# A change to a kernel

A Trainium2 kernel in raw Bass. Each change is traced through the code before it is run; then its result is given, and at the end why.

## The inputs

From the reference program:

~~~python
D_MODEL = 2048
BATCH = 1
SEQ = 256
DEPTH = 1
HEAD_DIM = 128
MOBA_HEADS = 8
MOBA_BLOCK = 256
MOBA_TOPK = 3
DSA_HEADS = 8
IDX_HEADS = 16
IDX_DIM = 64
DSA_TOPK_MAX = 256
D_FF = 4 * D_MODEL
ROPE_THETA = 10000.0
Q_CHUNK = 32
RMS_EPS = 1e-6
MOBA_W = MOBA_HEADS * HEAD_DIM
DSA_W = DSA_HEADS * HEAD_DIM
IN_SIZES = (3 * MOBA_W, 3 * DSA_W, IDX_HEADS * IDX_DIM, IDX_DIM, IDX_HEADS, D_MODEL, D_MODEL)
D_IN = 3 * MOBA_W + 3 * DSA_W + IDX_HEADS * IDX_DIM + IDX_DIM + IDX_HEADS + 2 * D_MODEL
MIX_WIDTH = D_MODEL
DSWA_HEADS = (MIX_WIDTH // 2) // HEAD_DIM
DSWA_CONFIGS = ((128, 1), (512, 4), (2048, 16))
ROT_DIM = HEAD_DIM // 4
ROPE_THETA_2 = 500000.0
MLA_HEADS = (MIX_WIDTH // 2) // HEAD_DIM
Q_LORA_RANK = 512
KV_LORA_RANK = 512
QK_NOPE_DIM = 128
QK_ROPE_DIM = 64
V_HEAD_DIM = 128
D_FF_2 = 4 * D_MODEL
Q_BLOCK = 128
NORM_EPS = 1e-6
NEG_INF = -1e30
A_WIDTH = DSWA_HEADS * HEAD_DIM
IN_COLS = 3 * A_WIDTH + Q_LORA_RANK + KV_LORA_RANK + QK_ROPE_DIM
def setup_inputs(seed=0):
    out = dict(first_inputs(seed))
    for name, value in second_inputs(seed + 1).items():
        if name != "x":
            out[name + "_2"] = value
    return out
def setup_inputs(seed=0):
    import zlib
    import numpy as np
    out = dict(_drawn_inputs(seed))
    spreads = {}
    factors = {'g_pre_mix': 2.67,
     'g_post_mix': 4.01,
     'g_pre_ffn': 6.216,
     'g_post_ffn': 5.18,
     'q_latent_norm_2': 8.0,
     'kv_latent_norm_2': 2.726,
     'norm_attn_post_2': 4.732,
     'norm_mlp_pre_2': 4.114,
     'norm_mlp_post_2': 4.998}
    for name, (base, spread) in spreads.items():
        noise = np.random.default_rng([zlib.crc32(name.encode()), seed]).standard_normal(out[name].shape)
        drawn = base * np.exp(spread * noise) if base else spread * noise
        out[name] = __import__('jax').numpy.asarray(drawn.astype(out[name].dtype))
    for name, factor in factors.items():
        out[name] = (out[name] * factor).astype(out[name].dtype)
    return out
~~~

## The kernel

This version passes the check below. Parts that the changes do not touch are left out, as marked.

~~~python
from collections import deque
from contextlib import ExitStack
import numpy as np
import concourse.bass as bass
from concourse import mybir
ALU = mybir.AluOpType
ACT = mybir.ActivationFunctionType
F32 = mybir.dt.float32
F32R = mybir.dt.float32r
I32 = mybir.dt.int32
AX_X = mybir.AxisListType.X
D = 2048
# ... lines 13 to 17 left out
SCALE = 128.0 ** -0.5
MLA_SCALE = 192.0 ** -0.5
# ... lines 20 to 28 left out
C_ID, C_COS, C_SIN, C_ICOS, C_ISIN, C_FREQ, C_N = 0, 128, 256, 512, 576, 704, 752
# ... lines 30 to 48 left out
X_TILES = [(k, min(2, k1 - k)) for k0, k1 in zip(PHASES, PHASES[1:]) for k in range(k0, k1, 2)]
# ... lines 50 to 59 left out
def slab_chunks(name):
    _, _, width, k0, k1 = SLABS[name]
# ... lines 62 to 64 left out
    pieces = [list(range(k, min(k + per, k1))) for k in range(k0, k1, per)]
    return [pieces[i:i + 2] for i in range(0, len(pieces), 2)]
def plan():
# ... lines 68 to 93 left out
    ada = [("a", c, j) for c in (3 * D, 3 * D + 1024, 2 * D, 2 * D + 1024, 4 * D, 4 * D + 1024) for j in range(8)]
# ... lines 95 to 101 left out
    kind, name, i = event
# ... lines 103 to 105 left out
        k0, k1 = PHASES[name:name + 2]
# ... lines 107 to 117 left out
        free = [i for i in last if i < RAW or n < until[5 if i >= 5 else 3]]
# ... lines 119 to 123 left out
class Signal:
    counting = True
    def __init__(self, sem):
        self.sem, self.n, self.at = sem, 0, {}
    def tick(self, *keys):
        self.n += 1
        for k in keys:
            assert self.at.get(k, self.n) == self.n, k
            self.at[k] = self.n
        return self.sem, 1
    def __call__(self, key):
        return self.sem, 1 if Signal.counting else self.at[key]
class Tally:
    def op(self, *args, **kw):
        return self
    matmul = transpose = activation = op
    tensor_tensor = tensor_scalar = scalar_tensor_tensor = tensor_copy = tensor_reduce = op
# ... lines 141 to 146 stand in the diff
    def wait_ge(self, sem, value):
        if self.seen.get(sem, 0) < value:
            self.seen[sem] = value
            self.eng.wait_ge(sem, value)
# ... lines 151 to 174 left out
    kind = task[0]
# ... lines 176 to 182 left out
def work_order():
    events = plan()
    items, pieces, parts = [], [], {}
    side, held, pending, tiles = deque(), deque(), [], deque()
    at = {"pos": 0, "ring": 0, "done": None}
    slots = [None] * RING
    def add(*item):
        items.append(item)
    def later(*task):
        side.append([task, 0])
    def steps(k=1):
        while k > 0 and side:
            task, i = side[0]
            if i == segments(task):
                side.popleft()
                continue
            side[0][1] += 1
            add("seg", task, i)
            k -= 1
    def finish(*task):
        while any(t == task for t, _ in side):
            steps(1)
# ... lines 205 to 211 stand in the diff
        if room is None:
            slot, before = at["ring"] % RING, slots[at["ring"] % RING]
            slots[slot] = len(pieces)
            at["ring"] += 1
# ... lines 216 to 222 stand in the diff
    def split(n, room=None):
        if n < len(events) and events[n][0] == "g" and n not in parts:
            for j in range(len(slab_chunks(events[n][1])[events[n][2]])):
                split_piece(n, j, room and room[j])
    def ada(n):
        add("ada", n)
        return [n] if events[n][2] == {"s": 15, "p": 3, "a": 7}[events[n][0]] else []
    def colsum(n):
# ... lines 231 to 239 left out
    def products():
        while held:
            add("product", held.popleft())
    def evac(name, t, b):
# ... lines 244 to 250 left out
    def run(name, rate=1, head=None, tail=None, room=None, begin=0):
        i, total = begin, len(slab_chunks(name))
        width = SLABS[name][2]
        while i < total:
# ... lines 255 to 257 left out
            hooks = {(0, nb - 1): lambda: steps(max(1, rate // 2))}
            many = 1
            if head is not None and i == 0:
                many, hooks = 3, head
            if tail is not None and i == total - 3:
                many, hooks = 3, tail
# ... lines 264 to 295 left out
            else:
                for t in range(2):
                    for b in range(nb):
                        cut, between = hooks.get((t, b, "within"), (0, None))
                        if cut:
                            add("bank", name, ps[:cut], t, b, i == 0, False)
                            between()
# ... lines 303 to 309 stand in the diff
            for m in due:
                colsum(m)
            pending.extend(sums)
            if hooks is head:
                split(nx)
# ... lines 315 to 405 stand in the diff
            for s in range(2):
                if g == 0 and s == 0:
                    after(c, f"{f}u00")
                    if c in LATE:
                        add("spread")
                    add("row", f, 0)
                else:
                    run(f"{f}u{g}{s}")
                if not tall(f"{f}u{g}{s}"):
                    later("gm", f, g, s)
            for s in range(2):
# ... lines 417 to 424 stand in the diff
    def first_sums(*ns):
        for n in ns:
            ada(n)
            add("rowvec", n)
            if n == 0:
                add("xnorm")
# ... lines 431 to 476 left out
    run("ya0")
    later("mix", 0)
    run("ga1")
    finish("mix", 0)
    run("ya1")
    add("row", "mix", 1)
# ... lines 483 to 489 stand in the diff
    later("latents")
    run("kr2")
    run("q2")
    finish("latents")
# ... lines 494 to 501 left out
    run("v2")
    later("attention", "D")
    add("row", "att", 0)
    for s in range(2):
# ... lines 506 to 512 stand in the diff
    add("total2", 3, 1)
    update(3, 1, 0, 4)
# ... lines 515 to 520 stand in the diff
    def sb(name, shape, dt=F32):
        return ctx.enter_context(nc.sbuf_tensor(name, shape, dt))
    def sem(name):
        return ctx.enter_context(nc.semaphore(f"s_{name}"))
# ... lines 525 to 529 left out
    with ExitStack() as early:
        raw += [early.enter_context(nc.sbuf_tensor(f"raw{RAW + i}", [128, 2048], F32)) for i in range(RAW_EARLY)]
    U = sb("U", [128, 16, 2, 256], F32R)
    wh = [sb(f"wh{i}", [128, 1024], F32R) for i in range(RING)]
    wl = [sb(f"wl{i}", [128, 1024], F32R) for i in range(RING)]
# ... lines 535 to 541 stand in the diff
    CAUS = sb("CAUS", [128, 384])
    DB = sb("DB", [128, 384])
    QKT = sb("QKT", [128, 512])
    RT = sb("RT", [128, 512])
    TMP = sb("TMP", [128, 512])
# ... lines 547 to 553 left out
    RS = sb("RS", [128, 8])
# ... lines 555 to 559 left out
    RN = sb("RN", [128, 2])
    bank = [ctx.enter_context(nc.psum_tensor(f"ps{i}", [128, 512], F32)) for i in range(8)]
# ... lines 562 to 567 left out
    colsum, rowvec = signal("colsum"), signal("rowvec")
    hi, evac_a, high, scaled = signal("hi"), signal("evac_a"), signal("high"), signal("scaled")
    copied, expd, root, squared = signal("copied"), signal("expd"), signal("root"), signal("squared")
    silu_exp, xq, sine, tail_sq = signal("silu_exp"), signal("xq"), signal("sine"), signal("tail_sq")
    xnorm_v, affine_v = signal("xnorm_v"), signal("affine_v")
    lo, acc, summed, mods = signal("lo"), signal("acc"), signal("summed"), signal("mods")
    evac_v, halves, roped, stat = signal("evac_v"), signal("halves"), signal("roped"), signal("stat")
    maxed, recip, prob, picked = signal("maxed"), signal("recip"), signal("prob"), signal("picked")
    weighed, silu, angle, product = signal("weighed"), signal("silu"), signal("angle"), signal("product")
    mixed, xnew, rowed, affine = signal("mixed"), signal("xnew"), signal("rowed"), signal("affine")
    diagonal, across, spread = signal("diagonal"), signal("across"), signal("spread")
    idn = CT[:, C_ID:C_ID + 128]
    events, items, pieces = work_order()
# ... lines 581 to 588 left out
    def Mu(u, n, pat=None, **kw):
        v = M[:, u * 1024:(u + n) * 1024]
        return v.rearrange(pat, **kw) if pat else v
    def m2(u):
        return Mu(u, 2, "p (t n) -> p t n", t=2)
    def m4(u):
        return Mu(u, 4, "p (t n) -> p t n", t=2)
# ... lines 596 to 624 left out
        kind = stage(name)
        if kind == "down":
            return b == 0 and (name[:2] == "ob" or name[2] == "0")
        return kind in ("first", "gate", "up") or (kind == "m" and b == 0)
# ... lines 629 to 663 left out
    def att_ready(A):
# ... lines 665 to 668 left out
        if A == "M":
            return [(roped, ("uq", 1)), *in_m("uq0"), *in_m("uq1"), *in_m("ukv0"), *in_m("ukv1")]
        return [(roped, ("q2", 1)), (roped, ("k2", 1)), *in_m("q2"), *in_m("k2"), *in_m("v2")]
# ... lines 672 to 683 stand in the diff
    def cl_scale(c, k):
        if c == 0:
            return AV[:, 3, k:k + 1]
# ... lines 687 to 693 stand in the diff
    def turn_place(task, seg):
        kind = task[0]
        if kind == "turnx":
            k, nk = X_TILES[task[1]]
            return task, 5 + task[1] % 2, k, HT[:, k:k + nk]
# ... lines 699 to 707 left out
        k0, _, j = REST[seg]
        return (*task, seg), 4 + j // 2, k0 + j, HT[:, k0 + j:k0 + j + 2]
    def turn_keys(task, seg):
        kind, k = task[0], turn_place(task, seg)[2]
# ... lines 712 to 720 left out
    def arrived(n):
        i, turn, _ = place[n]
# ... lines 723 to 728 left out
        kind, q, _ = events[n]
        return {"p": 256, "a": 1024}.get(kind) or 256 * (PHASES[q + 1] - PHASES[q])
    def mods_key(n):
        kind, c, _ = events[n]
# ... lines 733 to 735 left out
    def x_part(p, t):
        k, nk = X_TILES[p]
# ... lines 738 to 740 left out
    def sync(e):
        e.dma_start(VT[:, :], vecs).then_inc(vec_in, 16)
        for t in range(2):
            e.dma_start(X[:, t, :], x_in[0, 128 * t:128 * t + 128, :]).then_inc(x_landed[t], 16)
# ... lines 745 to 753 left out
        for t in range(2):
            for half in range(2):
                a = slice(1024 * half, 1024 * half + 1024)
                e.wait_ge(*xnew((3, t, 2 * half + 1)))
                e.dma_start(view[:, t, a], X[:, t, a]).then_inc(stored, 16)
        e.wait_ge(stored, 64)
    def gpsimd(e):
# ... lines 761 to 764 left out
        e.wait_ge(*halves(("o", "B", 7)))
        e.dma_start(DB[:, :], masks[1]).then_inc(ln_in, 16)
        e.wait_ge(*halves(("o", "A", 7)))
        e.dma_start(Mu(4, 2), rows[R_GT1].partition_broadcast(128)).then_inc(row_in[R_GT1], 16)
        for t in range(2):
            for b in range(2):
                e.wait_ge(*evac_v(("ya1", t, b)))
        e.dma_start(Mu(6, 2), rows[R_GPM].partition_broadcast(128)).then_inc(row_in[R_GPM], 16)
# ... lines 773 to 778 stand in the diff
        e.wait_ge(*product(("oa1", 1, 1)))
        e.dma_start(Mu(4, 2), rows[R_NMP].partition_broadcast(128)).then_inc(row_in[R_NMP], 16)
    def tensor(e):
        free = {b: () for b in range(8)}
        def bank_mm(name, ps, t, b, first, last):
# ... lines 784 to 789 left out
            for p in ps:
                H, L = piece_memory(p)
                ks = pieces[p]["ks"]
                for j, k in enumerate(ks):
# ... lines 794 to 798 left out
                    e.wait_ge(*halves(ready))
                    e.wait_ge(*hi(p))
                    e.matmul(o, ah, H[:, c:c + bw], start=k == k0, stop=False)
                    e.matmul(o, al, H[:, c:c + bw], start=False, stop=False)
                    e.wait_ge(*lo(p))
# ... lines 804 to 858 left out
        def column_sums(n):
# ... lines 860 to 888 left out
        def pair(task, seg, src, ready):
            key, b, k, _ = turn_place(task, seg)
            for s, q in free[b]:
                e.wait_ge(*s(q))
            for i in range(2):
                for t in range(2):
                    s, q = ready(t, k + i)
                    e.wait_ge(*s(q))
                    ins = e.transpose(bank[b][:, 256 * i + 128 * t:256 * i + 128 * t + 128], src(t, k + i), idn)
            ins.then_inc(*turned.tick(key))
            if task[0] in ("gm", "mix"):
                free[b] = [(halves, turn_keys(task, seg)[-1])]
            else:
                free[b] = [(scaled, (*task, seg))]
# ... lines 903 to 920 left out
        def turn_mix(task, seg):
            s = task[1]
            pair(task, seg, lambda t, k: m4(8)[:, t, 1024 * s + 128 * k:1024 * s + 128 * k + 128],
                 lambda t, k: (mixed, (s, t, k // 4)))
        def turn_latents(task, seg):
            if seg:
                pair(task, seg, lambda t, k: m2(4)[:, t, 128 * k:128 * k + 128],
# ... lines 928 to 943 stand in the diff
            for s, k in free[7]:
                e.wait_ge(*s(k))
            e.wait_ge(ones_set, 1)
            e.wait_ge(*diagonal(1))
            ins = e.matmul(bank[7][:, 0:256], ONES[:, :], DIAG, start=True, stop=True)
            ins.then_inc(*across.tick("g"))
            free[7] = [(spread, "g")]
        def thin_turned(name, w):
            for s, k in free[7]:
                e.wait_ge(*s(k))
            e.wait_ge(*evac_a((name, 0, 0)))
# ... lines 955 to 995 left out
        def attention(task, seg):
# ... lines 997 to 1048 left out
            if 0 <= h < 8:
# ... lines 1050 to 1059 left out
                if rope_key:
                    for s, k in free[7]:
                        e.wait_ge(*s(k))
                    for t in range(2):
                        ins = e.transpose(bank[7][0:64, 256 + 128 * t:384 + 128 * t], uq(t)[:, h, 128:192], idn)
                    ins.then_inc(*turned.tick(("qr", A, h)))
                    free7.append((copied, ("qr", A, h)))
            if free7:
# ... lines 1068 to 1074 stand in the diff
                thin(*what)
            elif kind == "tile":
                tile(*what)
            elif kind == "colsum":
                column_sums(*what)
# ... lines 1080 to 1089 left out
    def scalar(e):
        tmp = [None]
        ztile = [None] * 4
        def split(p):
            n, before = pieces[p]["n"], pieces[p]["before"]
            H, _ = piece_memory(p)
            c, w = pieces[p]["c"], pieces[p]["w"]
            e.wait_ge(*arrived(n))
            if before is not None:
                e.wait_ge(*gemm(("piece", before)))
            e.activation(H, raw[place[n][0]][:, c:c + w], ACT.Copy).then_inc(*hi.tick(p))
        def x_norm():
# ... lines 1102 to 1111 left out
        def float_out(task, seg, scale, shift):
# ... lines 1113 to 1116 left out
            nk = X_TILES[task[1]][1] if task[0] == "turnx" else 2
            for i in range(nk):
                kw = dict(scale=scale(k + i))
# ... lines 1120 to 1127 left out
        def x_turn(p):
            k, nk = X_TILES[p]
# ... lines 1130 to 1132 left out
            for t in range(2):
                e.activation(x_part(p, t), X[:, t, 128 * k:128 * k + 128 * nk], ACT.Identity,
                             scale=RS[:, t:t + 1]).then_inc(*xq.tick((p, t)))
# ... lines 1136 to 1153 left out
        def turn_const(task, seg):
            key, b, _, d = turn_place(task, seg)
            e.wait_ge(*turned(key))
            e.activation(d[:, :, 0, :], bank[b][:, :].rearrange("p (k n) -> p k n", k=2), ACT.Copy,
                         scale=1.0 if task[0] == "gm" else 0.5).then_inc(*high.tick(key))
        def turn_latents(task, seg):
# ... lines 1160 to 1167 left out
            e.wait_ge(*stat("lat"))
            e.activation(RS[:, 0:4], RS[:, 0:4], ACT.Sqrt).then_inc(*root.tick("lat"))
            e.wait_ge(*stat("rlat"))
            for t in range(2):
                for i in range(2):
                    a = m2(4)[:, t, 512 * i:512 * i + 512]
                    e.activation(a, a, ACT.Identity,
                                 scale=RS[:, 2 * t + i:2 * t + i + 1]).then_inc(*affine.tick(("lat", t, i)))
# ... lines 1176 to 1218 stand in the diff
                e.wait_ge(*xnew((c, t, 3)))
                if t:
                    e.wait_ge(*tail_sq((c, 0, 3)))
                e.activation(Mu(0, 2), X[:, t, :], ACT.Square,
                             accum_out=SS[:, 8 + 4 * t:9 + 4 * t]).then_inc(*tail_sq.tick((c, t, 3)))
            e.wait_ge(*stat(("n", c)))
            e.activation(RN[:, :], RN[:, :], ACT.Sqrt).then_inc(*root.tick(("n", c)))
# ... lines 1226 to 1234 stand in the diff
        def rotary(task, seg):
            if seg in (1, 3):
                dst = M[:, 4384:4480] if seg == 1 else ROT[:, 0:96]
                e.wait_ge(*angle((seg, "clip")))
                e.activation(dst, M[:, 4288:4384], ACT.Sin).then_inc(*sine.tick(seg))
        def ki(task, seg):
# ... lines 1241 to 1243 left out
            for t in range(2):
                p = bank[7][:, 128 * t:128 * t + 80]
                e.activation(KI[:, t, 0:64], p[:, 0:64], ACT.Copy).then_inc(*copied.tick(("ki", t)))
                ins = e.activation(WI[:, t, :], p[:, 64:80], ACT.Copy, scale=IDX_SCALE)
                ins.then_inc(*copied.tick(("thin", "kiwi") if t else ("wi", t)))
        def kr(task, seg):
            if seg == 0:
                e.wait_ge(*turned(("thin", "kr2")))
                e.wait_ge(*stat(("rn", 1)))
                for t in range(2):
                    e.activation(KI[:, t, 0:64], bank[7][:, 128 * t:128 * t + 64], ACT.Identity,
                                 scale=RN[:, t:t + 1]).then_inc(*copied.tick(("thin", "kr2") if t else ("kr2", 0)))
        def index(task, seg):
            if seg == 1:
                e.wait_ge(*turned("ik"))
                e.activation(QKT[:, 256:512], bank[7][:, 0:256], ACT.Copy).then_inc(*copied.tick("ik"))
# ... lines 1260 to 1330 left out
        def evac(name, t, b):
# ... lines 1332 to 1353 left out
            if kind == "gate":
# ... lines 1355 to 1357 left out
                e.activation(m2(6)[:, t, 512 * b:512 * b + 512], p, ACT.Tanh,
                             scale=0.5).then_inc(*evac_a.tick((name, t, b)))
            elif kind == "up":
                dst = m2(2 * int(name[3]))[:, t, 512 * b:512 * b + 512]
                kw = {}
                if late_factor(name):
                    e.wait_ge(*stat(("rn", late_factor(name))))
                    kw = dict(scale=RN[:, t:t + 1])
                e.activation(dst, p, ACT.Relu, **kw).then_inc(*evac_a.tick((name, t, b)))
            elif kind == "down":
                e.activation(y_dst(int(name[-1]), t, b), p, ACT.Copy).then_inc(*evac_a.tick((name, t, b)))
            else:
                kw = {}
                if late_factor(name):
                    e.wait_ge(*stat(("rn", late_factor(name))))
                    kw = dict(scale=RN[:, t:t + 1])
                e.activation(m_dst(name, t, b, bw), p, ACT.Identity if kw else ACT.Copy,
                             **kw).then_inc(*evac_a.tick((name, t, b)))
        def thin(name, ps):
# ... lines 1377 to 1380 left out
            e.activation(PB[0:w, 0:256], bank[0][0:w, 0:256], ACT.Copy).then_inc(*evac_a.tick((name, 0, 0)))
        def tile_out(name, i):
            key, z, d = tile_place(name, i)
            e.wait_ge(*gemm((name, i)))
            if ztile[i % 4] is not None:
                e.wait_ge(*halves(ztile[i % 4]))
            ztile[i % 4] = key
            e.activation(z, bank[i % 4][:, 256:512], ACT.Copy).then_inc(*evac_a.tick((name, i)))
            e.wait_ge(*evac_v((name, i, "u")))
            e.activation(d[:, 0, :], z, ACT.Copy).then_inc(*high.tick(key))
        def mark_tmp(task, seg):
            name = "kr" if task[0] == "kr" else task[1]
            tmp[0] = roped, (name, seg)
        tasks = {"turnx": turn_x, "gm": turn_const, "mix": turn_const, "latents": turn_latents, "rest": turn_rest,
                 "ki": ki, "kr": kr, "index": index, "attention": attention, "rot": rotary, "rope": mark_tmp}
# ... lines 1396 to 1403 stand in the diff
            elif kind == "evac":
                evac(*what)
                if stage(what[0]) == "branch" and what[0][:2] == "ya":
                    tmp[0] = mixed, (int(what[0][2]), what[1], what[2])
            elif kind == "thin":
# ... lines 1409 to 1435 left out
    def vector(e):
        tmp = [None]
        freed = [None]
        def split(p):
            n = pieces[p]["n"]
            H, L = piece_memory(p)
            c, w = pieces[p]["c"], pieces[p]["w"]
            e.wait_ge(*hi(p))
            e.tensor_tensor(L, raw[place[n][0]][:, c:c + w], H.bitcast(F32), ALU.subtract).then_inc(*lo.tick(p))
        def ada(n):
# ... lines 1446 to 1475 left out
        def column_sums(n):
            kind, col, _ = events[n]
# ... lines 1478 to 1499 left out
        def x_norm():
# ... lines 1501 to 1504 left out
        def low_out(task, seg):
            key, _, _, d = turn_place(task, seg)
            nk = X_TILES[task[1]][1] if task[0] == "turnx" else 2
            f = TMP[:, 0:256 * nk].rearrange("p (k n) -> p k n", k=nk)
            e.wait_ge(*high(key))
            e.tensor_tensor(d[:, :, 1, :], f, d[:, :, 0, :].bitcast(F32),
                            ALU.subtract).then_inc(*halves.tick(*turn_keys(task, seg)))
            tmp[0] = halves, turn_keys(task, seg)[-1]
        def x_halves(p):
            key, b, k, d = turn_place(("turnx", p), 0)
            e.wait_ge(*high((key, 1)))
            e.wait_ge(*tmp[0][0](tmp[0][1]))
            for i in range(2):
                f = TMP[:, 256 * i:256 * i + 256]
                e.tensor_scalar(f, bank[b][:, 256 * i:256 * i + 256], AV[:, 1, k + i:k + i + 1], AV[:, 0, k + i:k + i + 1],
                                ALU.mult, ALU.add).then_inc(*affine_v.tick((p, i)))
                e.wait_ge(*affine_v((p, i)))
                e.tensor_tensor(d[:, i, 1, :], f, d[:, i, 0, :].bitcast(F32),
                                ALU.subtract).then_inc(*halves.tick(*turn_keys(key, 0)[2 * i:2 * i + 2]))
            tmp[0] = halves, turn_keys(key, 0)[-1]
        def turn_const(task, seg):
            key, b, _, d = turn_place(task, seg)
            e.wait_ge(*high(key))
            e.scalar_tensor_tensor(d[:, :, 1, :], bank[b][:, :].rearrange("p (k n) -> p k n", k=2),
                                   1.0 if task[0] == "gm" else 0.5, d[:, :, 0, :].bitcast(F32), ALU.mult,
                                   ALU.subtract).then_inc(*halves.tick(*turn_keys(task, seg)))
        def turn_latents(task, seg):
            if seg:
                low_out(task, seg)
                return
            e.wait_ge(*squared(("lat", 1, 1)))
# ... lines 1536 to 1548 stand in the diff
            t, h = seg // (heads // step), step * (seg % (heads // step))
            v = z(t)[:, h:h + step, :]
            f = TMP[:, 0:step * 2 * half].rearrange("p (h d) -> p h d", h=step)
            if tmp[0] is not None:
                e.wait_ge(*tmp[0][0](tmp[0][1]))
            for i in range(2):
                x2 = v[:, :, (1 - i) * half:(2 - i) * half]
                sv = sin(t)[:, i * half:(i + 1) * half].unsqueeze(1).to_broadcast([128, step, half])
                e.tensor_tensor(f[:, :, i * half:(i + 1) * half], x2, sv, ALU.mult).then_inc(*roped.tick((name, seg, i)))
# ... lines 1558 to 1560 left out
            e.tensor_tensor(x1, x1, cv, ALU.mult).then_inc(*roped.tick((name, seg, 2)))
# ... lines 1562 to 1670 left out
                e.tensor_scalar(S, S, SENT, -NEG, ALU.is_equal, ALU.mult).then_inc(*picked.tick("is"))
# ... lines 1672 to 1675 left out
        def attention(task, seg):
            A = task[1]
            step = seg - 2 if A == "M" else seg - 1
            scale = MLA_SCALE if A == "M" else SCALE
# ... lines 1680 to 1723 left out
        def product_of(key):
# ... lines 1725 to 1727 left out
        def evac(name, t, b):
# ... lines 1729 to 1794 left out
        def total(c, t):
            e.wait_ge(*squared((products_of(c)[1], t, 1)))
            e.tensor_reduce(RS[:, 2 + t:3 + t], SS[:, 4 * t:4 * t + 4], AX_X, ALU.add).then_inc(*stat.tick(("sum", c, t)))
            e.wait_ge(*stat(("sum", c, t)))
            mean(RS[:, 4 + t:5 + t], RS[:, 2 + t:3 + t], D, ("tot", c, t))
        def total_end(c, t):
            e.wait_ge(*root(("tot", c, t)))
            e.reciprocal(RS[:, 4 + t:5 + t], RS[:, 4 + t:5 + t]).then_inc(*stat.tick(("ry", c, t)))
        def update(c, t, i):
            a = slice(512 * i, 512 * i + 512)
            e.wait_ge(*stat(("ry", c, t)))
            e.wait_ge(*product((products_of(c)[i // 2], t, i % 2)))
            e.scalar_tensor_tensor(X[:, t, a], m4(UY[c])[:, t, a], RS[:, 4 + t:5 + t], X[:, t, a], ALU.mult,
                                   ALU.add).then_inc(*xnew.tick((c, t, i)))
        def factor(c):
# ... lines 1810 to 1812 left out
            e.reciprocal(RN[:, :], RN[:, :]).then_inc(*stat.tick(("rn", c)))
        def spread_factors():
            e.wait_ge(const_in, 16)
            for t in range(2):
                e.tensor_scalar(DIAG[:, 128 * t:128 * t + 128], idn, RN[:, t:t + 1], None,
                                ALU.mult).then_inc(*diagonal.tick(t))
            e.wait_ge(*across("g"))
            e.tensor_copy(RB, bank[7][:, 0:256]).then_inc(*spread.tick("g"))
        def norm(c, t):
            e.wait_ge(*tail_sq((c, t, 3)))
            e.tensor_reduce(RS[:, 6 + t:7 + t], SS[:, 8 + 4 * t:12 + 4 * t], AX_X, ALU.add).then_inc(*stat.tick(("nsum", c, t)))
            e.wait_ge(*stat(("nsum", c, t)))
# ... lines 1825 to 1842 stand in the diff
        e.wait_ge(*silu_exp("c"))
        e.tensor_scalar(TMP[:, 0:16], TMP[:, 0:16], 1.0, None, ALU.add).then_inc(*silu.tick(0))
        e.wait_ge(*silu(0))
        e.reciprocal(TMP[:, 0:16], TMP[:, 0:16]).then_inc(*silu.tick(1))
# ... lines 1847 to 1859 stand in the diff
                stages[kind](*what)
    Signal.counting = True
# ... lines 1862 to 1904 left out
def kernel(**inputs):
# ... lines 1906 to 1916 left out
    parts = []
# ... lines 1918 to 1932 left out
~~~

## The check

Each version is built for the chip and then run in the instruction-level simulator with its race detector on. The run must end, and the outputs must be finite and agree with the reference within bounds. A version can fail by a data race, a semaphore race, a deadlock, NaN or inf, wrong values, a read of memory that it has not written, or a refusal by the build. The simulator fills memory that was never written with NaN and refuses most reads of bytes that still belong to an earlier tile.

## Change 1, to the kernel above

~~~diff
--- before.py
+++ after.py
@@ -141,6 +141,12 @@
     tensor_tensor_reduce = reciprocal = max = match_replace = memset = dma_start = then_inc = op
     def wait_ge(self, sem, value):
         return None
+def work_of(items, engine):
+    for item in items:
+        if item[0] not in ("PE", "ACT", "DVE"):
+            yield item
+        elif item[0] == engine:
+            yield item[1:]
 class Unmet:
     def __init__(self, eng):
         self.eng, self.seen = eng, {}
@@ -205,7 +211,7 @@
     def drain():
         while side:
             steps(1)
-    def split_piece(n, j, room=None, kind="split"):
+    def split_piece(n, j, room=None, only=()):
         _, name, i = events[n]
         width = 128 if tall(name) else SLABS[name][2]
         chunk = slab_chunks(name)[i]
@@ -216,7 +222,7 @@
         else:
             slot, before = room, at["done"]
         parts.setdefault(n, []).append(len(pieces))
-        add(kind, len(pieces))
+        add(*only, "split", len(pieces))
         pieces.append({"n": n, "ks": chunk[j], "width": width, "w": width * len(chunk[j]),
                        "c": sum(width * len(q) for q in chunk[:j]), "slot": slot, "before": before,
                        "last": j == len(chunk) - 1})
@@ -303,7 +309,9 @@
                         add("bank", name, ps[cut:], t, b, i == 0 and not cut, i + many == total)
                         if (t, b) == (1, nb - 1):
                             at["done"] = ps[-1]
-                        if i + many == total:
+                        if (t, b, "out") in hooks:
+                            hooks[t, b, "out"]()
+                        elif i + many == total:
                             evac(name, t, b)
                         if (t, b) in hooks:
                             hooks[t, b]()
@@ -315,91 +323,91 @@
             if hooks is not tail:
                 steps(rate // 2)
             i += many
-    def tail_hooks(c):
+    def turn(c, t, k0):
+        add("turn", c, t, k0)
+        add("high", c, t, k0)
+        add("low", c, t, k0)
+    def tail_hooks(c, name):
         def early():
+            products()
             split(at["pos"], [("HT", 1, 0), ("HT", 1, 1)])
-        def first():
+        def second_early():
+            split(at["pos"] + 1, EARLY_ROOM[c])
+        def last_first():
             add("total", c, 0)
             products()
             add("total2", c, 0)
             update(c, 0, 0, 4)
-        def norm():
-            add("norm", c, 0)
-            products()
-        def second_early():
-            products()
-            split(at["pos"] + 1, [("M", 1, 0), ("M", 3, 0) if c == 1 else ("U", 1, 0)])
-        def first_late():
+        def first():
             add("total", c, 0)
             add("total2", c, 0)
-            update(c, 0, 0, 2)
+            update(c, 0, 0, 4 if c == 0 else 2)
+        def norm():
+            add("ACT", "evac", name, 1, 0)
+            add("norm", c, 0)
+            add("DVE", "evac", name, 1, 0)
         def within():
-            add("turn", c, 0, 0)
-            add("high", c, 0, 0)
-            add("low", c, 0, 0)
-            for j in range(2):
-                split_piece(at["pos"] + 2, j, kind="hi")
+            if c == 0:
+                split_piece(at["pos"] + 2, 0, only=("ACT",))
+            turn(c, 0, 0)
+            if c == 0:
+                add("ACT", "evac", name, 1, 1)
+            turn(c, 0, 2)
+            if c in LATE:
+                for j in range(2):
+                    split_piece(at["pos"] + 2, j, only=("ACT",))
+        def out():
+            add("DVE", "total", c, 1)
+            add("DVE", "evac", name, 1, 1)
+        hooks = {"begin": early, (0, 0): second_early, (0, 1): first}
         if c == 3:
-            return {(0, 1): first}
+            return {(0, 1): last_first}
         if c in LATE:
-            return {"begin": early, (0, 0): second_early, (0, 1): first_late, (1, 0): lambda: update(c, 0, 2, 4),
-                    (1, 1, "within"): (2, within)}
-        return {(0, 0): early, (0, 1): first, (1, 0): norm}
+            return {**hooks, (1, 0): lambda: update(c, 0, 2, 4), (1, 1, "within"): (2 if c == 1 else 3, within)}
+        return {**hooks, (1, 0, "out"): norm, (1, 1, "within"): (5, within), (1, 1, "out"): out}
     def update(c, t, i0, i1):
         for i in range(i0, i1):
             add("update", c, t, i)
-    def after_late(c, name):
+    def after(c, name):
         n = at["pos"]
-        lows = parts[n + 2]
         def second():
-            for k0 in (0, 4):
-                add("turn", c, 1, k0)
-                add("high", c, 1, k0)
-                add("low", c, 1, k0)
+            for k0 in (0, 2, 4):
+                turn(c, 1, k0)
+        def normed_second():
+            add("norm", c, 1)
         def products_in():
             products()
             update(c, 1, 2, 4)
+            split(n + 3)
         def factors():
             steps(1)
             add("factor", c)
-        add("lo", lows[0])
-        add("turn", c, 0, 4)
-        add("high", c, 0, 4)
-        add("total", c, 1)
-        add("low", c, 0, 4)
-        add("lo", lows[1])
-        add("total2", c, 1)
-        update(c, 1, 0, 2)
+        if c in LATE:
+            lows = parts[n + 2]
+            add("DVE", "split", lows[0])
+            add("PE", "turn", c, 0, 4)
+            add("ACT", "turn", c, 0, 4)
+            add("ACT", "high", c, 0, 4)
+            add("total", c, 1)
+            add("DVE", "low", c, 0, 4)
+            add("DVE", "split", lows[1])
+            add("total2", c, 1)
+            update(c, 1, 0, 2)
+            head = {(0, 1, "within"): (3, second), (0, 1): products_in, (1, 0): factors}
+        else:
+            add("PE", "turn", c, 0, 4)
+            add("ACT", "turn", c, 0, 4)
+            add("ACT", "high", c, 0, 4)
+            add("ACT", "total", c, 1)
+            add("DVE", "split", parts[n + 2][0])
+            add("DVE", "low", c, 0, 4)
+            add("total2", c, 1)
+            split_piece(n + 2, 1)
+            update(c, 1, 0, 4)
+            add("norm", c, 1)
+            head = {(0, 1): second, (1, 0): lambda: (steps(1), split(n + 3))}
         side.appendleft([("rest", c), 0])
-        run(name, head={(0, 1, "within"): (3, second), (0, 1): products_in, (1, 0): factors})
-        finish("rest", c)
-    def after(c, name):
-        if c in LATE:
-            after_late(c, name)
-            return
-        n = at["pos"]
-        def second():
-            for k0 in (0, 4):
-                add("turn", c, 1, k0)
-                add("high", c, 1, k0)
-                add("low", c, 1, k0)
-        add("turn", c, 0, 0)
-        add("turn", c, 0, 4)
-        add("high", c, 0, 0)
-        add("total", c, 1)
-        products()
-        add("total2", c, 1)
-        add("low", c, 0, 0)
-        add("high", c, 0, 4)
-        split_piece(n + 1, 0)
-        add("low", c, 0, 4)
-        split_piece(n + 1, 1)
-        update(c, 1, 0, 4)
-        add("norm", c, 1)
-        products()
-        split(n + 2)
-        side.appendleft([("rest", c), 0])
-        run(name, head={(0, 0): second, (1, 0): lambda: steps(1)})
+        run(name, head=head)
         finish("rest", c)
     def ffn(f, c):
         for g in range(4):
@@ -417,8 +425,8 @@
                 hooks = None
                 if (g, s) == (3, 1):
                     drain()
-                    hooks = tail_hooks(1 if f == "f" else 3)
-                run(f"{f}d{g}{s}", tail=hooks, room=[("M", 0, 0) if f == "f" else ("HT", 0, 0), ("HT", 0, 1)])
+                    hooks = tail_hooks(1 if f == "f" else 3, f"{f}d31")
+                run(f"{f}d{g}{s}", tail=hooks, room=[("M", 0) if f == "f" else ("HT", 0, 0), ("HT", 0, 1)])
             if g == 1 and f == "f":
                 add("row", f, 1)
                 later("srow", f)
@@ -483,7 +491,7 @@
     later("mix", 1)
     later("srow", "mix")
     run("wo0")
-    run("wo1", tail=tail_hooks(0), room=[("U", 0, 0), ("U", 0, 1)])
+    run("wo1", tail=tail_hooks(0, "wo1"), room=[("U", 0, 0), ("U", 0, 1)])
     drain()
     ffn("f", 0)
     after(1, "c2")
@@ -506,7 +514,7 @@
         run(f"ob{s}", 2)
     finish("attention", "D")
     for s in range(2):
-        run(f"oa{s}", tail=tail_hooks(2) if s else None, room=[("M", 0, 0), ("HT", 0, 1)])
+        run(f"oa{s}", tail=tail_hooks(2, "oa1") if s else None, room=[("M", 0), ("HT", 0, 1)])
     ffn("g", 2)
     add("total", 3, 1)
     products()
@@ -515,6 +523,7 @@
     assert at["pos"] == len(events) and not side
     return events, items, pieces
 LATE = (1, 2)
+EARLY_ROOM = ([("M", 3), ("M", 5)], [("M", 1), ("M", 3)], [("M", 1), ("U", 1, 0)])
 PRODUCTS = {"fd30": (1, 0), "fd31": (1, 1), "oa0": (2, 0), "oa1": (2, 1), "gd30": (3, 0), "gd31": (3, 1)}
 def build(nc, stream, vecs, rows, consts, masks, x_in, pos_in, out):
     ctx = ExitStack()
@@ -535,7 +544,7 @@
     HT = sb("HT", [128, 16, 2, 256], F32R)
     X = sb("X", [128, 2, D])
     with ExitStack() as early:
-        MR = early.enter_context(nc.sbuf_tensor("MR", [128, 8 * 1024], F32R))
+        MR = early.enter_context(nc.sbuf_tensor("MR", [128, 12 * 1024], F32R))
     M = sb("M", [128, 12 * 1024])
     VT = sb("VT", [128, V_N])
     CT = sb("CT", [128, C_N])
@@ -672,12 +681,12 @@
     HALF = ((0, 128), (128, 384))
     REST = ((6, 2, 0), (8, 4, 0), (8, 4, 2), (12, 4, 0), (12, 4, 2))
     UY = (0, 8, 8, 8)
-    def xn(c):
-        return X if c in LATE else m4(8 - UY[c])
+    def xn(c, t):
+        return X[:, t, :] if c in LATE else Mu(0 if t else 8, 2)
     def ready_to_turn(c, t, i):
         if c in LATE:
             return xnew, (c, t, i)
-        return (affine if t == 0 else xnorm_v), ("n", c, t, i)
+        return (affine if t == 0 and i > 1 else xnorm_v), ("n", c, t, i)
     def late_factor(name):
         return 1 if name in ("c2", "kr2", "q2", "k2", "v2") else 2 if name[:2] == "gu" else None
     RB, DIAG = ACC[:, 0:256], ACC[:, 256:512]
@@ -687,7 +696,7 @@
         v = V_NATT if c == 1 else V_NMLP
         return VT[:, v + k:v + k + 1]
     def cl_float(t, k0):
-        return {(0, 0): TMP[:, :], (0, 4): RT[:, 0:256], (1, 0): QKT[:, :], (1, 4): RT[:, 256:512]}[t, k0]
+        return RT[:, 256 * t:256 * t + 256] if k0 == 4 else (TMP, QKT)[t][:, 128 * k0:128 * k0 + 256]
     def tile_place(name, i):
         k = 8 * int(name[3]) + i
         return ("u", name[0], int(name[2]), k), M[:, 2048 + 256 * (i % 4):2304 + 256 * (i % 4)], U[:, k]
@@ -773,6 +782,7 @@
         e.wait_ge(*product(("wo1", 1, 1)))
         e.dma_start(Mu(4, 2), rows[R_GT2].partition_broadcast(128)).then_inc(row_in[R_GT2], 16)
         e.wait_ge(*rowed("mix"))
+        e.wait_ge(*evac_a(("fu00", 0, 0)))
         e.dma_start(Mu(6, 2), rows[R_GPF].partition_broadcast(128)).then_inc(row_in[R_GPF], 16)
         e.wait_ge(*halves(("o", "M", 7)))
         e.dma_start(Mu(6, 2), rows[R_NAP].partition_broadcast(128)).then_inc(row_in[R_NAP], 16)
@@ -928,16 +938,16 @@
                      lambda t, k: (affine, ("lat", t, k // 4)))
         def turn_rest(task, seg):
             c = task[1]
-            pair(task, seg, lambda t, k: xn(c)[:, t, 128 * k:128 * k + 128], lambda t, k: ready_to_turn(c, t, k // 4))
+            pair(task, seg, lambda t, k: xn(c, t)[:, 128 * k:128 * k + 128], lambda t, k: ready_to_turn(c, t, k // 4))
         def turn(c, t, k0):
-            b, nk = (4 + t, 4) if k0 == 0 else (6 + t, 2)
+            b = 4 + k0 // 2
             for s, k in free[b]:
                 e.wait_ge(*s(k))
-            for k in range(nk):
-                s, q = ready_to_turn(c, t, k0 // 4)
-                e.wait_ge(*s(q))
-                a = 128 * (k0 + k)
-                ins = e.transpose(bank[b][:, 128 * k:128 * k + 128], xn(c)[:, t, a:a + 128], idn)
+            s, q = ready_to_turn(c, t, k0 // 4)
+            e.wait_ge(*s(q))
+            for k in range(k0, k0 + 2):
+                col = 128 * (k - k0)
+                ins = e.transpose(bank[b][:, col:col + 128], xn(c, t)[:, 128 * k:128 * k + 128], idn)
             ins.then_inc(*turned.tick(("cl", c, t, k0)))
             free[b] = [(scaled, ("cl", c, t, k0))]
         def spread_factors():
@@ -1068,7 +1078,7 @@
                 free[7] = free7
         tasks = {"turnx": turn_x, "gm": turn_u, "mix": turn_mix, "latents": turn_latents, "rest": turn_rest, "ki": ki,
                  "kr": kr, "index": index, "attention": attention}
-        for kind, *what in items:
+        for kind, *what in work_of(items, "PE"):
             if kind == "bank":
                 bank_mm(*what)
             elif kind == "thin":
@@ -1176,43 +1186,42 @@
         def normed(c, i):
             a = slice(512 * i, 512 * i + 512)
             e.wait_ge(*stat(("rn", c, 0)))
-            e.activation(xn(c)[:, 0, a], X[:, 0, a], ACT.Identity, scale=RS[:, 0:1]).then_inc(*affine.tick(("n", c, 0, i)))
+            e.activation(xn(c, 0)[:, a], X[:, 0, a], ACT.Identity, scale=RS[:, 0:1]).then_inc(*affine.tick(("n", c, 0, i)))
         def turn_rest(task, seg):
             c = task[1]
             if seg in (0, 1) and c not in LATE:
                 normed(c, seg + 2)
             float_out(task, seg, lambda k: cl_scale(c, k), (lambda k: AV[:, 2, k:k + 1]) if c == 0 else None)
         def turn(c, t, k0):
-            b, nk = (4 + t, 4) if k0 == 0 else (6 + t, 2)
+            b = 4 + k0 // 2
             f = cl_float(t, k0)
             e.wait_ge(*turned(("cl", c, t, k0)))
             if (t, k0) == (0, 0) and tmp[0] is not None:
                 e.wait_ge(*tmp[0][0](tmp[0][1]))
             if k0 == 0 and t == 1:
                 e.wait_ge(squared.sem, squared.n)
-            if k0:
+            if k0 == 4:
                 e.wait_ge(*picked("db"))
             if c:
                 e.wait_ge(*halves(("h", c, k0, t)))
-            for k in range(nk):
+            for k in range(2):
                 kw = dict(scale=cl_scale(c, k0 + k))
                 if c == 0:
                     kw["bias"] = AV[:, 2, k0 + k:k0 + k + 1]
                 a = slice(128 * k, 128 * k + 128)
                 ins = e.activation(f[:, a], bank[b][:, a], ACT.Identity, **kw)
-                ins.then_inc(*scaled.tick(("cl", c, t, k0) if k == nk - 1 else ("cl", c, t, k0, k)))
-            if (t, k0) == (0, 0):
-                tmp[0] = halves, ("h", c + 1, 0, 0)
+                ins.then_inc(*scaled.tick(("cl", c, t, k0) if k else ("cl", c, t, k0, 0)))
+            if (t, k0) == (0, 2):
+                tmp[0] = halves, ("h", c + 1, 2, 0)
         def higher(c, t, k0):
-            nk = 4 if k0 == 0 else 2
             e.wait_ge(*scaled(("cl", c, t, k0)))
-            f = cl_float(t, k0).rearrange("p (k n) -> p k n", k=nk)
-            e.activation(HT[:, k0:k0 + nk, 0, 128 * t:128 * t + 128], f, ACT.Copy).then_inc(*high.tick(("cl", c, t, k0)))
+            f = cl_float(t, k0).rearrange("p (k n) -> p k n", k=2)
+            e.activation(HT[:, k0:k0 + 2, 0, 128 * t:128 * t + 128], f, ACT.Copy).then_inc(*high.tick(("cl", c, t, k0)))
         def update(c, t, i):
             a = slice(512 * i, 512 * i + 512)
             if c == 0:
                 e.wait_ge(*xnew((c, t, i)))
-                e.activation(xn(c)[:, t, a], X[:, t, a], ACT.Square,
+                e.activation(xn(c, t)[:, a], X[:, t, a], ACT.Square,
                              accum_out=SS[:, 8 + 4 * t + i:9 + 4 * t + i]).then_inc(*tail_sq.tick((c, t, i)))
         def factor(c):
             for t in range(2):
@@ -1226,9 +1235,6 @@
         def norm(c, t):
             e.wait_ge(*stat(("n", c, t)))
             e.activation(RS[:, t:t + 1], RS[:, t:t + 1], ACT.Sqrt).then_inc(*root.tick(("n", c, t)))
-            if t == 0:
-                normed(c, 0)
-                normed(c, 1)
         def total(c, t):
             e.wait_ge(*stat(("tot", c, t)))
             e.activation(RS[:, 4 + t:5 + t], RS[:, 4 + t:5 + t], ACT.Sqrt).then_inc(*root.tick(("tot", c, t)))
@@ -1396,8 +1402,8 @@
         e.wait_ge(vec_in, 16)
         e.activation(TMP[:, 0:16], VT[:, V_C:V_C + 16], ACT.Exp, scale=-1.0).then_inc(*silu_exp.tick("c"))
         tmp[0] = silu, "c"
-        for kind, *what in items:
-            if kind in ("split", "hi"):
+        for kind, *what in work_of(items, "ACT"):
+            if kind == "split":
                 split(*what)
             elif kind == "factor":
                 factor(*what)
@@ -1536,13 +1542,13 @@
             mean(RS[:, 0:4], SS[:, 0:4], 512, "lat")
             e.wait_ge(*root("lat"))
             e.reciprocal(RS[:, 0:4], RS[:, 0:4]).then_inc(*stat.tick("rlat"))
-        def normed(c, i):
+        def normed(c, t, i):
             a = slice(512 * i, 512 * i + 512)
-            e.wait_ge(*stat(("rn", c, 1)))
-            e.tensor_scalar(xn(c)[:, 1, a], X[:, 1, a], RS[:, 1:2], None, ALU.mult).then_inc(*xnorm_v.tick(("n", c, 1, i)))
+            e.wait_ge(*stat(("rn", c, t)))
+            e.tensor_scalar(xn(c, t)[:, a], X[:, t, a], RS[:, t:t + 1], None, ALU.mult).then_inc(*xnorm_v.tick(("n", c, t, i)))
         def turn_rest(task, seg):
             if seg in (0, 1) and task[1] not in LATE:
-                normed(task[1], seg + 2)
+                normed(task[1], 1, seg + 2)
             low_out(task, seg)
         def rope_part(name, z, heads, half, cos, sin, seg):
             step = max(1, min(heads, 256 // half))
@@ -1825,18 +1831,16 @@
             mean(RS[:, t:t + 1], RS[:, 6 + t:7 + t], D, ("n", c, t))
             e.wait_ge(*root(("n", c, t)))
             e.reciprocal(RS[:, t:t + 1], RS[:, t:t + 1]).then_inc(*stat.tick(("rn", c, t)))
-            if t:
-                normed(c, 0)
-                normed(c, 1)
+            for i in range(2):
+                normed(c, t, i)
         def low(c, t, k0):
-            nk = 4 if k0 == 0 else 2
-            d, k = slice(128 * t, 128 * t + 128), slice(k0, k0 + nk)
-            f = cl_float(t, k0).rearrange("p (k n) -> p k n", k=nk)
+            d, k = slice(128 * t, 128 * t + 128), slice(k0, k0 + 2)
+            f = cl_float(t, k0).rearrange("p (k n) -> p k n", k=2)
             e.wait_ge(*high(("cl", c, t, k0)))
             e.tensor_tensor(HT[:, k, 1, d], f, HT[:, k, 0, d].bitcast(F32),
-                            ALU.subtract).then_inc(*halves.tick(*[("h", c + 1, k0 + j, t) for j in range(nk)]))
-            if (t, k0) == (0, 0):
-                tmp[0] = halves, ("h", c + 1, 0, 0)
+                            ALU.subtract).then_inc(*halves.tick(*[("h", c + 1, k0 + j, t) for j in range(2)]))
+            if (t, k0) == (0, 2):
+                tmp[0] = halves, ("h", c + 1, 2, 0)
         row_sums = {"mix": max(n for n, ev in enumerate(events) if ev[0] == "a" and ev[1] // D == 2),
                     "f": max(n for n, ev in enumerate(events) if ev[0] == "a" and ev[1] // D == 5)}
         c = VT[:, V_C:V_C + 16]
@@ -1847,13 +1851,13 @@
         e.wait_ge(*silu(1))
         e.tensor_tensor(c, c, TMP[:, 0:16], ALU.mult).then_inc(*silu.tick("c"))
         tmp[0] = silu, "c"
-        stages = {"split": split, "lo": split, "factor": factor, "spread": lambda: spread_factors(), "ada": ada, "colsum": column_sums, "xnorm": x_norm, "evac": evac, "product": product_of,
+        stages = {"split": split, "factor": factor, "spread": lambda: spread_factors(), "ada": ada, "colsum": column_sums, "xnorm": x_norm, "evac": evac, "product": product_of,
                   "total": total, "total2": total_end, "update": update, "norm": norm, "low": low, "xhalves": x_halves, "tileout": tile_out,
                   "tilelow": tile_low}
         tasks = {"turnx": low_out, "gm": turn_const, "mix": turn_const, "latents": turn_latents, "rest": turn_rest,
                  "ki": ki, "kr": kr, "index": index, "attention": attention, "rot": rotary, "rope": rope,
                  "srow": scale_row}
-        for kind, *what in items:
+        for kind, *what in work_of(items, "DVE"):
             if kind == "seg":
                 tasks[what[0][0]](*what)
             elif kind in stages:
~~~

### Trace

**Step 1. Hunks in order.**
- `work_of` filters items tagged "PE", "ACT" or "DVE" per engine. `split_piece` swaps `kind` for the prefix `only`; the kinds "hi" and "lo" go away.
- `run` gains a `(t, b, "out")` hook that replaces the generated `evac`.
- `after_late` is merged into `after`, and `tail_hooks` is reworked. Class c=0 now turns inside the last bank, with cut 5. Turns move 2 k at a time.
- The M rooms become `("M", i)`. `EARLY_ROOM` is added; `MR` grows to 12*1024.
- `xn(c, t)`: for c=0, t=0 is `Mu(8, 2)` and t=1 is `Mu(0, 2)`.
- `cl_float` uses TMP, QKT and RT in 256-column pieces.
- gpsimd adds a wait on `evac_a(("fu00", 0, 0))` before the R_GPF row.
- Turn banks become `4 + k0 // 2`, that is 4, 5, 6. Norm parts i=0,1 for t=0 move from ACT to DVE.

**Step 2. Filter and split.** An untagged item reaches every engine; `("ACT", "split", p)` becomes `("split", p)` on ACT alone. Each `only=("ACT",)` piece needs a DVE half. For c=0, piece 0 of pos+2 gets `add("DVE", "split", parts[n + 2][0])`, and piece 1 is a plain `split_piece(n + 2, 1)`. For LATE both pieces get `lows[0]` and `lows[1]`. Every `lo` therefore has an issuer.

**Step 3. Space.** `MR` sits in an `ExitStack` that closes before `M` of 12*1024 fp32 is allocated. 12*1024*4 = 49152 bytes per partition equals M, so the overlay adds nothing to M's extent.

**Step 4. Room indices.** `piece_memory` is left out, so its treatment of a two-element M tuple cannot be read. The sizes fit 2048 columns per index: index 3 ended at 8192, the old MR, and index 5 ends at 12288, the new MR. On that reading M3 is units 6,7 and M5 is units 10,11.

**Step 5. Were c=0 products lost?** The old c=0 path called `products()` in `first`, `norm` and `after`; the new one calls it only in `early`. `update` waits `product((products_of(c)[i // 2], t, i % 2))`, so a product still held would stop DVE on itself. But `PRODUCTS` lists only fd30, fd31, oa0, oa1, gd30 and gd31, with no wo name. The new order, `add("DVE", "total", c, 1)` then `add("DVE", "evac", name, 1, 1)`, fits a wo product made in the evacuation. The evac body is left out; the printed table points away from a lost product. For c=3, `last_first` keeps `products()`.

**Step 6. Engine orders in the c=0 tail.**
- After bank (0,1): `total`, `total2`, four updates. ACT squares into `xn(0,0)`.
- "out" of (1,0): ACT runs evac(1,0), then the norm's sqrt. DVE runs norm(0,0), waits `root`, runs two `normed`, then evac(1,0). The sqrt waits only `stat`, which DVE ticks before waiting `root`.
- Bank (1,1), three chunks of two pieces: PE runs `ps[:5]`, turns k0=0 and k0=2, then `ps[5:]`. ACT: split, turn 0, high 0, evac(1,1), turn 2, high 2. DVE: low 0, low 2, total(0,1), evac(1,1).
- ACT's evac(1,1) awaits the last piece. PE reaches that piece without ACT's turn 2; k0=2 uses bank 5 and k0=0 bank 4. DVE's low 2 then waits ACT, which is free once PE ends.

No cycle shows in the printed waits.

**Step 7. TMP across evac(1,1).** ACT sets `tmp[0]` only after `(0, 2)`, so evac(1,1) falls between two uses. Could it overwrite TMP[:,0:256] before low 0 reads it? ACT's loop marks TMP after an evac only for `what[0][:2] == "ya"`. The wait `squared.sem, squared.n` guards QKT before the t=1 turns, which places the square scratch in QKT. The wo evac body is unseen, but nothing printed puts it in TMP. TMP[:,256:512] was covered by the wait at (0,0).

**Step 8. xn(0,1) on Mu(0,2).** This is also y for t=0, since `UY[0]` is 0. ACT's square waits `xnew((0, 1, i))`, and DVE ticked all of `(0, 0, i)` earlier on that counter. So y is consumed before the overwrite. The fu00 evac later writes `m2(0)`, the same units, but it waits a gemm that needs all 16 k. PE issued the t=1 transposes before it, and MATMULs complete in program order by the Trainium skill's TensorE page.

**Step 9. xn(0,0) on Mu(8,2).** DVE's `normed(0, 0, i)` writes over ACT's scratch only after `tail_sq((c, t, 3))`. Turns at k0=0, 2, 4 use i=0, 0, 1, and `ready_to_turn` gives `xnorm_v`. ACT still makes i=2,3 in rest segments 0 and 1, matching `t == 0 and i > 1`.

**Step 10. Pieces at M3 and M5.** Units 10,11 held `mixed` for t=1; turn_mix reads end before wo1's last chunks can run, and the split waits `gemm(("piece", before))`. The new xn leaves these units free. Units 6,7 held R_GPM, consumed by `rowed("mix")`. R_GPF would land on a live piece under `rowed` alone; the added wait closes this, because evac(fu00,0,0) belongs to the final chunk, after the head group of three.

**Step 11. HT rooms and rest.** Pos pieces occupy HT k 8..15. The hook at (1,0) takes `steps(1)`, rest segment 0, which is k 6,7. Later segments follow bank (1,1), so pieces are read before the overwrite. Turns write k 0..5 only.

**Step 12. Head of fu00.** DVE: split, low(0,0,4), total2, split, updates, norm(0,1). ACT: high 4, sqrt of total, split, squares, sqrt of norm. `root` and `stat` alternate without a cross. Banks 4..6 are reused for t=1 under `free[b]` with `scaled`; lows read SBUF floats. Key `("h", 1, 2, 0)` is ticked by the k0=2 low.

**Step 13. Ring.** The old c=0 path split n+1 and n+2, four ring pieces, before its head ran; a two-slot ring would already have stopped there. The new path takes n+2 and n+3. Whether event pos+2 is always of kind "g" lies in `plan`, left out.

**Step 14. Weighing.** No printed line yields a cycle, an unordered overwrite or a missing tick. The unseen parts are `piece_memory`, the wo evac and `plan`. The riskiest new access is the piece in Mu(6,2), closed by `e.wait_ge(*evac_a(("fu00", 0, 0)))`. The likeliest alternative is a deadlock from the tail's reordered evacuations. The forecast is a pass.

Verdict before the run: it passes the check (chance of passing: 70 in 100).

### Result

The version passed the check. It also gave the right result on a Trainium2 chip.

## Why change 1 passed

A near version failed with a data race:

~~~text
PsumBankConflict: PSUM bank conflict (core 0): Activation READ(ps4) and the earlier PE WRITE(ps4) both use PSUM bank 4, partitions 0-31, and nothing orders them: the earlier instruction is PE instruction #3321 and engine Activation is only synchronized with PE instructions through #3319.
Prior Instruction I-13398 :  PE Matmult out=[dt.float32@ps4_set+384:[[512, 128], [1, 128]]] in=[dt.float32@CT_set:[[752, 128], [1, 128]], dt.float32@M_set+8576:[[12288, 128], [1, 128]]] start_tensor_calc=True stop_tensor_calc=True is_transpose=True tile_size=(128, 128) tile_position=(0, 0)  update:S[s_turned]++1
[cut]
~~~

From that version to this one:

~~~diff
--- before.py
+++ after.py
@@ -941,12 +941,11 @@
             pair(task, seg, lambda t, k: xn(c, t)[:, 128 * k:128 * k + 128], lambda t, k: ready_to_turn(c, t, k // 4))
         def turn(c, t, k0):
-            b = 4 + t if k0 < 4 else 6 + t
-            if k0 != 2:
-                for s, k in free[b]:
-                    e.wait_ge(*s(k))
+            b = 4 + k0 // 2
+            for s, k in free[b]:
+                e.wait_ge(*s(k))
             s, q = ready_to_turn(c, t, k0 // 4)
             e.wait_ge(*s(q))
             for k in range(k0, k0 + 2):
-                col = 128 * (k % 4)
+                col = 128 * (k - k0)
                 ins = e.transpose(bank[b][:, col:col + 128], xn(c, t)[:, 128 * k:128 * k + 128], idn)
             ins.then_inc(*turned.tick(("cl", c, t, k0)))
@@ -1195,5 +1194,5 @@
             float_out(task, seg, lambda k: cl_scale(c, k), (lambda k: AV[:, 2, k:k + 1]) if c == 0 else None)
         def turn(c, t, k0):
-            b = 4 + t if k0 < 4 else 6 + t
+            b = 4 + k0 // 2
             f = cl_float(t, k0)
             e.wait_ge(*turned(("cl", c, t, k0)))
@@ -1210,6 +1209,6 @@
                 if c == 0:
                     kw["bias"] = AV[:, 2, k0 + k:k0 + k + 1]
-                col = 128 * ((k0 + k) % 4)
-                ins = e.activation(f[:, 128 * k:128 * k + 128], bank[b][:, col:col + 128], ACT.Identity, **kw)
+                a = slice(128 * k, 128 * k + 128)
+                ins = e.activation(f[:, a], bank[b][:, a], ACT.Identity, **kw)
                 ins.then_inc(*scaled.tick(("cl", c, t, k0) if k else ("cl", c, t, k0, 0)))
             if (t, k0) == (0, 2):
~~~

The break was easiest in the split turns: PE writes one two-k turn while ACT still scales the previous one. Here `b = 4 + k0 // 2` puts k0=0, 2 and 4 in banks 4, 5 and 6. Each turn waits on `free[b]`, which is then set to `[(scaled, ("cl", c, t, k0))]`, so PE rewrites a bank only after ACT's last scaling read of it.

The near version used `b = 4 + t if k0 < 4 else 6 + t` and skipped the `free` wait for k0=2. The t=0 turns at k0=0 and k0=2 then shared bank 4, in columns 0 to 255 and 256 to 511. The message names a PE transpose to `ps4_set+384` from `M_set+8576`. 8576 is 8192+384, that is k=3 of `xn(0, 0)`, and it carries the turn's `turned` tick. ACT was synchronized only through #3319, likely the tick of k=1; its bank-4 read is therefore likely the k0=0 scaling.

Disjoint columns do not help. The message's rule is that one bank and partition range used by two engines needs an order. The Trainium skill's PSUM page agrees: a different address in the same bank and quadrant still collides. The near version has no chip run printed. The present version gave the right result on a chip.

The trace in hindsight. Steps 6 and 12 decided it: "k0=2 uses bank 5 and k0=0 bank 4", and reuse "under `free[b]` with `scaled`". Neither was framed as a bank conflict; the trace ranked the piece in Mu(6,2) as riskiest.



Steps 4, 5, 7, 10, 11 and 13 leaned on left-out lines: `piece_memory`, the wo evac body, the ring size and `plan`. The pass settles that the whole version met the check, so no deadlock or missing product followed from those doubts. It does not confirm the unit layout read in step 4 or QKT as the square scratch in step 7.

To carry over. When one PSUM turn is split into smaller turns so that PE can run ahead of ACT, check that each part has its own bank or waits for the other engine's last read of that bank; disjoint columns of one bank are not enough.
